# A change to a kernel

A Trainium2 kernel in raw Bass. Each change is traced through the code before it is run; then its result is given, and at the end why.

## The inputs

From the reference program:

~~~python
D_MODEL = 1024
BATCH = 1
SEQ = 256
DEPTH = 1
DEC_BATCH = 8
DEC_SEQ = 4
PAST_LEN = 1024
PAGE_SIZE = 128
SSD_HEADS = 16
SSD_HEAD_DIM = 64
SSD_WIDTH = SSD_HEADS * SSD_HEAD_DIM
SSD_GROUPS = 2
SSD_STATE = 128
SSD_CHUNK = 128
CONV_WIDTH = 4
CONV_CH = SSD_WIDTH + 2 * SSD_GROUPS * SSD_STATE
ATT_HEADS = 8
ATT_HEAD_DIM = 64
ATT_WIDTH = ATT_HEADS * ATT_HEAD_DIM
MOBA_BLOCK = 256
MOBA_TOPK = 3
MOBA_QBLOCK = 32
REL_BUCKETS = 32
REL_MAX_DIST = 128
MIX_WIDTH = SSD_WIDTH + ATT_WIDTH
SPLIT_IDX = [SSD_WIDTH, SSD_WIDTH + CONV_CH, SSD_WIDTH + CONV_CH + SSD_HEADS,
             SSD_WIDTH + CONV_CH + SSD_HEADS + ATT_WIDTH,
             SSD_WIDTH + CONV_CH + SSD_HEADS + 2 * ATT_WIDTH]
IN_PROJ = SSD_WIDTH + CONV_CH + SSD_HEADS + 3 * ATT_WIDTH
MEM_LEN = 256
CA_HEADS = 4
CA_HEAD_DIM = 128
CA_WIDTH = CA_HEADS * CA_HEAD_DIM
FF = 4 * D_MODEL
EPS = 1e-5
kernel_name = 'hymba_ssd_moba_memory_decoder_step'
~~~

The reference program's inputs, by name, type and shape:

~~~text
x_prompt: float32 [1, 256, 1024]
x_sample: float32 [8, 4, 1024]
cache_k: float32 [1, 80, 128, 8, 64]
cache_v: float32 [1, 80, 128, 8, 64]
cache_mem_k: float32 [1, 8, 256, 4, 128]
cache_mem_v: float32 [1, 8, 256, 4, 128]
state_conv: float32 [1, 8, 3, 1536]
state_ssm: float32 [1, 8, 16, 64, 128]
page_table: int32 [8, 8]
mem_prompt: float32 [1, 256, 1024]
norm_mix: float32 [1, 1024]
w_in: float32 [1, 1024, 4112]
conv_w: float32 [1, 4, 1536]
conv_b: float32 [1, 1536]
dt_bias: float32 [1, 16]
a_log: float32 [1, 16]
d_skip: float32 [1, 16]
ssd_norm: float32 [1, 1024]
rel_bias: float32 [32, 8]
w_out: float32 [1, 1536, 1024]
norm_ca: float32 [1, 1024]
norm_mem: float32 [1, 1024]
w_ca_q: float32 [1, 1024, 512]
w_ca_kv: float32 [1, 1024, 1024]
w_ca_o: float32 [1, 512, 1024]
norm_mlp: float32 [1, 1024]
w_up: float32 [1, 1024, 4096]
w_down: float32 [1, 4096, 1024]
norm_final: float32 [1024]
~~~

## The kernel

This version passes the check below. Parts that the changes do not touch are left out, as marked.

~~~python
import math
from contextlib import ExitStack
import numpy as np
import concourse.bass as bass
from concourse import mybir
F32 = mybir.dt.float32
I32 = mybir.dt.int32
ALU = mybir.AluOpType
ACT = mybir.ActivationFunctionType
AX = mybir.AxisListType
ds = bass.ds
P = 128
D = 1024
DT = D // P
NP_ = 256
NB, NI = 8, 4
NS = NB * NI
T = NP_ + NS
# ... lines 19 to 28 left out
NPAGE = PAST // PAGE
BUCKETS, MAXD = 32, 128
EPS = 1e-5
NEG = -1e30
SLOTS = 4
G = 2
GB = NB // G
XPAD = CW - 1 + NP_ + NB * (CW - 1 + NI)
XS = CW - 1 + NP_
IN_Z, IN_X, IN_DT, IN_Q, IN_K, IN_V = 0, 1024, 2560, 2576, 3088, 3600
TOKS = [(0, 128), (128, 128), (256, 32)]
TURN_BANKS, FEW_BANKS, SCORES = [2, 3, 6], [2, 3], 4
# ... lines 41 to 47 stand in the diff
                     ("conv_b", 12), ("conv_w", 48)):
    VEC[_name] = at
    at += _rows
VROWS = at
def bucket(n):
    half = BUCKETS // 2
    if n < half:
        return n
    return min(BUCKETS - 1, half + int(math.log(n / half) / math.log(MAXD / half) * (BUCKETS - half)))
def constants():
    f = np.float32
    k, j = np.arange(P)[:, None], np.arange(P)[None, :]
    c = {"ident": np.eye(P, dtype=f), "later": (k > j).astype(f), "upto": (k <= j).astype(f)}
# ... lines 61 to 68 left out
        for key in range(PAST):
# ... lines 70 to 93 left out
    c["pair_of"] = (h // 2 == np.arange(DT)[None, :]).astype(f)
    return c
def make_plan():
    seq = []
    def pair(kind, n):
        seq.append(("tile", kind, n, 0))
        seq.append(("tile", kind, n, 1))
    def tile(kind, n, half):
        seq.append(("tile", kind, n, half))
    def unit(*a):
        seq.append(("unit",) + a)
    def item(*a):
        seq.append(a)
    def keys(group, k, kind, n, between=None):
        item("kt", group, k, 0)
        tile(kind, n, 0)
        if between:
            seq.append(between)
        item("ks", group, k, 0)
        item("kt", group, k, 1)
        unit("K", group, k)
        tile(kind, n, 1)
        item("ks", group, k, 1)
# ... lines 117 to 124 stand in the diff
    item("memt", 2)
    item("memt", 3)
    item("qrep")
    keys(0, 0, "qk", 2, ("ss", "mem"))
    item("tab")
    keys(0, 1, "m", 0)
    keys(0, 2, "qk", 3)
    keys(0, 3, "m", 1)
    item("own", 0)
    pair("m", 2)
    keys(1, 0, "m", 3)
    item("norm", 0)
# ... lines 137 to 190 left out
    item("kvtok", 0, 2)
    item("yo", 0, 0)
    item("seg", 0, 2)
    item("yo", 0, 1)
    item("seg", 0, 3)
    item("yo", 0, 2)
    item("yo", 0, 3)
    item("sst", 0)
    item("kvtok", 2, 3)
    item("tok", 1)
    item("sums", 1)
    item("seg", 1, 0)
    item("seg", 1, 1)
    item("yo", 1, 0)
# ... lines 205 to 212 stand in the diff
    item("zsq", 2)
    item("sst", 1)
    item("zsq", 3)
    item("heads_in", "self")
# ... lines 217 to 232 stand in the diff
    item("head", "self", 4)
    unit("V", 1, 1)
    tile("oz", 1, 1)
    item("head", "self", 5)
    tile("oz", 2, 0)
    unit("V", 1, 2)
    item("head", "self", 6)
    tile("oz", 2, 1)
    item("head", "self", 7)
    unit("V", 1, 3)
    tile("oz", 3, 0)
    item("pvown", 1)
    item("heads_end", "self")
    tile("oz", 3, 1)
# ... lines 247 to 285 left out
NORM = {"x": 0, "mem": 1, "ssd": 2, "ca": 3, "mlp": 4}
# ... lines 287 to 289 left out
for s in SEQ:
    if s[0] == "tile":
        if s[3] == 0 and s[1] in WIDE and s[2] % 2:
            BLOCK[s[1:3]] = BLOCK[(s[1], s[2] - 1)]
        elif s[3] == 0:
            BLOCK[s[1:3]] = len(BLOCKS)
            BLOCKS.append(s[1:3])
# ... lines 297 to 311 left out
        for kind, name in HELD.items():
# ... lines 313 to 317 left out
    BANK[t] = 4 + t[2] if t[:2] == ("qk", 0) else len(BANK) % 2
    IN_BANK[t] = _last.get(BANK[t])
    _last[BANK[t]] = t
N_HEADS = {"self": H, "cross": CROSS}
HEAD0 = {"self": 0, "cross": H}
CHUNKS = [2, 0, 1]
PLACE = {q: p for p, q in enumerate(CHUNKS)}
def seg_no(q, hg):
    return 0 if q == 2 else 1 + 4 * q + hg
def last_out(q, hg):
    k = seg_no(q, hg) - 2
# ... lines 329 to 335 stand in the diff
    LAST_IN_BANK[b] = key
    if engine is None:
        engine = "act" if sum(1 for k in TURN_KEYS if k in FREELY) % 2 == 0 else "dve"
        FREELY.add(key)
    TURN[key] = len(TURN)
    EVICTOR[key] = engine
    PLACE_OF[key] = sum(1 for k in TURN_KEYS if EVICTOR[k] == engine) + 1
    TURN_KEYS.append(key)
FREELY, IN_SCORES, IN_UPDATES = set(), [], []
def plan_turns():
    turn("mix", "dve")
    for c in range(DT):
        turn(("x", c))
    for s in SEQ:
        if s[0] == "bias":
            BANKS_NOW[0] = MORE_BANKS
        if s == ("heads_in", "cross"):
            BANKS_NOW[0] = TURN_BANKS
# ... lines 354 to 360 stand in the diff
        elif s[0] == "vec":
            turn("vec", "dve")
        elif s[0] == "qrep":
            turn(("qrep", 0)), turn(("qrep", 1))
        elif s[0] == "ss":
            turn(s, "act"), FREELY.add(s)
        elif s[0] == "memt":
            turn(("mem", 2 * s[1]), "both"), turn(("mem", 2 * s[1] + 1), "both")
        elif s[0] == "tab":
            for i in range(4):
                turn(("tab", i), "dve")
        elif s[0] == "hist":
            turn("conv")
        elif s[0] == "kvtok":
            for g in range(*s[1:]):
                turn(("ktok", g)), turn(("vtok", g))
# ... lines 377 to 379 left out
        elif s[0] == "own":
            turn(s)
            if s[1] == 1:
                BANKS_NOW[0] = TURN_BANKS
# ... lines 384 to 438 left out
N_UP, N_PAIRS = FT // 2, DT // 2
# ... lines 440 to 446 left out
K_TILES = {"qk": 8, "v": 8, "z": 8, "x": 8, "m": 8, "oz": 8, "oa": 4, "caq": 8, "cao": 4}
def build(nc, I, O, scratch):
    ctx = ExitStack()
    with ctx:
# ... lines 451 to 454 left out
        ps = ctx.enter_context(nc.psum_tensor("ps", [P, 8, 512], F32))
        ident = sb("ident", [P, P])
# ... lines 457 to 460 left out
        head_rows, pair_of = sb("head_rows", [SH, P]), sb("pair_of", [SH, DT])
        vec_rows, vec = sb("vec_rows", [VROWS, P]), sb("vec", [P, VROWS])
# ... lines 463 to 465 left out
        small = sb("small", [P, 96])
        eps_t = sb("eps_t", [P, 1])
        wring = sb("wring", [P, SLOTS, 2048])
        wdt = sb("wdt", [P, DT, SH])
        big = sb("big", [P, 2 * 4096 + DT * T])
        kvring = big[:, 0:8192].rearrange("p (s b c n) -> p s b c n", s=2, b=GB, c=2)
        z = big[:, 8192:8192 + DT * T].rearrange("p (c t) -> p c t", c=DT)
        ff = big[:, 0:FT * T]
        hT, hw = sb("hT", [P, DT * T]), sb("hw", [P, DT, T])
        h3 = hT[:, :].rearrange("p (c t) -> p c t", c=DT)
# ... lines 476 to 486 left out
        sq, acc, rstd = sb("sq", [P, 2, T]), sb("acc", [P, 2, T]), sb("rstd", [P, T])
# ... lines 488 to 500 left out
        memw = tmp[:, xpad_at:xpad_at + 2048].rearrange("p (c t) -> p c t", c=DT)
# ... lines 502 to 507 left out
        mstage = part(1024).rearrange("p (s t) -> p s t", s=2)
# ... lines 509 to 530 left out
        ohT = sb("ohT", [P, 512])
        ebuf = ohT[:, :]
        at[0] = xpad_at
        biasP = part(4 * 384).rearrange("p (s k) -> p s k", s=4)
        PL = part(2 * 384).rearrange("p (s k) -> p s k", s=2)
        osb = part(512)
        osbs = [osb, ohT[:, :]]
        PTp = part(2 * 384).rearrange("p (s k) -> p s k", s=2)
        assert at[0] <= ssd_at
        SEEN = [slice(0, P), slice(P, 384)]
        PLc = tmp[:, xpad_at:xpad_at + 1024].rearrange("p (s q k) -> p s q k", s=2, q=2)
        PTc = tmp[:, xpad_at + 1024:xpad_at + 2048].rearrange("p (s m q) -> p s m q", s=2, m=2)
        PT = [qs[:, :, :, :].rearrange("p c b n -> p (c b n)")[:, P * c:P * c + P] for c in range(8)] + [PT8]
# ... lines 544 to 550 stand in the diff
        dts = [acc[0:SH, i, :] for i in range(2)] + [dts_rows[0:SH, i * T:(i + 1) * T] for i in range(4)]
        sums = sb("sums", [SH, NB + 1])
        psums = sb("psums", [SH, DT, NB + 1])
        dec = sb("dec", [P, DT, NB + 1])
        dtok = sb("dtok", [P, 32])
        ex = sb("ex", [P, 48])
        at[0] = ssd_at
        xKT = part(8 * 1024).rearrange("p (g c b t) -> p g c b t", g=G, c=4, b=GB)
        assert at[0] <= T_FREE - 140
        logit_x = tmp[:, 0:512].rearrange("p (g t) -> p g t", g=2)
        xPT = tmp[:, 512:1024].rearrange("p (g c t) -> p g c t", g=2, c=2)
        qzf = qz[:, :, :, :].rearrange("p s c t -> p (s c t)")
# ... lines 563 to 572 left out
        assert (DT // 2, HALF) == (4, 144)
# ... lines 574 to 581 left out
        zf = big[:, 8192:8192 + DT * T]
# ... lines 583 to 591 left out
        def sm(s, a, b):
            return small[:, 24 * s + a:24 * s + b]
        x_in = [sem(f"x_in{i}") for i in range(2)]
        ident_in, mix_in, vec_in, const_in = sem("ident_in"), sem("mix_in"), sem("vec_in"), sem("const_in")
# ... lines 596 to 604 left out
        hw_done, memw_done, zeros_made, qs_clear = sem("hw_done"), sem("memw_done"), sem("zeros_made"), sem("qs_clear")
# ... lines 606 to 614 left out
        kst_out = [sem(f"kst_out{i}") for i in range(5)]
# ... lines 616 to 622 left out
        p_scores, p_bound, p_exp, p_probs = sem("p_scores"), sem("p_bound"), sem("p_exp"), sem("p_probs")
        ff_done, reads_taken = sem("ff_done"), sem("reads_taken")
        fin_ps, fin_sq, fin_mul, fin_tot = sem("fin_ps"), sem("fin_sq"), sem("fin_mul"), sem("fin_tot")
        fin_root, fin_inv, y_dve, y_act, y_out = sem("fin_root"), sem("fin_inv"), sem("y_dve"), sem("y_act"), sem("y_out")
        ws_made, hs_made, fs_made, p1_made, relu_done = sem("ws_made"), sem("hs_made"), sem("fs_made"), sem("p1_made"), sem("relu_done")
        def bank(key):
            return TURN_BANK[key]
        def turned(e, key):
            if EVICTOR[key] == "both":
                e.wait_ge(sq_done, 8 * NORM["mem"] + key[1] + 1)
            else:
                e.wait_ge(turn_dve if EVICTOR[key] == "dve" else turn_act, PLACE_OF[key])
# ... lines 635 to 641 stand in the diff
        def in_ps(e, key):
            e.wait_ge(turn_ps, TURN[key] + 1)
        def kv_ready(e, unit):
            n = UNIT[unit]
            e.wait_ge(kv_in[n % 2], sum(KV_DMAS[m] * 16 for m in range(n % 2, n + 1, 2)))
            if SHARED[n]:
                e.wait_ge(kv_pool[n % 2], sum(KV_POOL[m] * 16 for m in range(n % 2, n + 1, 2)))
        def block_ready(e, key):
            g = BLOCK[key]
            e.wait_ge(landed[g % SLOTS], 16 * (g // SLOTS + 1))
        def tile_done(e, key):
            e.wait_ge(dense_out, EVICT[key] + 1)
# ... lines 654 to 671 left out
        w_in, w_kv = I["w_in"], I["w_ca_kv"]
        def block_source(kind, n):
            w, row, col = {"qk": (w_in, 0, IN_Q), "v": (w_in, 0, IN_V), "z": (w_in, 0, IN_Z), "x": (w_in, 0, IN_X),
                           "m": (w_kv, 0, 0), "oz": (I["w_out"], 0, 0), "oa": (I["w_out"], D, 0),
                           "caq": (I["w_ca_q"], 0, 0), "cao": (I["w_ca_o"], 0, 0)}[kind]
            k, width = K_TILES[kind], 512 if kind in WIDE else 256
            return w[row:row + k * P, col + 256 * n:col + 256 * n + width].rearrange("(k p) n -> p k n", p=P)
        fsum, ftot = small[:, 0:12].rearrange("p (g m) -> p g m", g=3), small[:, 12:15]
        froot, finv = small[:, 15:18], small[:, 18:21]
# ... lines 681 to 698 left out
        def load_pages(e, n, lo, hi, signal):
            u, cache = UNITS[n], I["cache_k"]
# ... lines 701 to 704 left out
        def load_values(e, n, w, signal):
            u, cache = UNITS[n], I["cache_v"]
# ... lines 707 to 713 left out
        def _(sp):
# ... lines 715 to 721 left out
            def load_unit(n):
# ... lines 723 to 726 left out
                    load_pages(sp, n, 0, NPAGE // 2 if SHARED[n] else NPAGE, kv_in)
                elif u[0] == "V":
                    for w in range(1 if SHARED[n] else 2):
                        load_values(sp, n, w, kv_in)
                elif u[0] in ("MK", "MV"):
                    cache = I["cache_mem_k"] if u[0] == "MK" else I["cache_mem_v"]
                    for b in range(GB):
                        sp.dma_start(dst[:, b], cache[u[1] * GB + b].rearrange("(c p) n -> p c n", p=P))\
                            .then_inc(kv_in[n % 2], 16)
                else:
                    for b in range(GB):
# ... lines 738 to 751 stand in the diff
                sp.dma_start(vec_rows[VEC[name]:VEC[name] + rows.shape[0], :], rows).then_inc(vec_in, 16)
            sp.dma_start(pages[0:1, :], I["page_table"].rearrange("b w -> (b w)").unsqueeze(0)).then_inc(pages_in, 16)
            load_block(1)
            sp.dma_start(memin, I["mem_prompt"].rearrange("(g p) n -> p g n", p=P)).then_inc(mem_in, 16)
            sp.wait_ge(pages_in, 16)
            load_unit(0)
            load_block(2)
            in_ps(sp, ("x", DT - 1))
            sp.dma_start(rb4[:, :], bass.AP(I["rel_bias"].tensor, 0, [[0, NI], [H, BUCKETS], [1, H]])).then_inc(tab_in, 16)
            sp.dma_start(rb_tab[:, :], I["rel_bias"]).then_inc(tab_in, 16)
            sp.dma_start(step_of[:, :], I["step_of"]).then_inc(tab_in, 16)
            sp.dma_start(oh_s, I["onehot_s"]).then_inc(tab_in, 16)
            sp.dma_start(oh_p, I["onehot_p"]).then_inc(tab_in, 16)
            sp.dma_start(mask_p, I["mask_p"]).then_inc(tab_in, 16)
            load_unit(1)
            load_block(3)
            sp.dma_start(cvin, I["state_conv"]).then_inc(cv_in, 16)
            for dst, name in ((place, "place"), (mask_own, "mask_own")):
                sp.dma_start(dst[:, :], I[name]).then_inc(own_in, 16)
            def load_constants():
                for dst, name in ((later, "later"), (upto, "upto"), (later_s, "later_s"), (upto_s, "upto_s"),
                                  (batch_of, "batch_of"), (head_rows, "head_rows"), (pair_of, "pair_of")):
                    sp.dma_start(dst[:, :], I[name]).then_inc(const_in, 16)
                for i, name in enumerate(("dt_bias", "a_log", "d_skip")):
                    sp.dma_start(hcol[:, i:i + 1], I[name].rearrange("(h o) -> h o", o=1)).then_inc(const_in, 16)
                sp.dma_start(wdt[:, :, :], w_in[:, IN_DT:IN_DT + SH].rearrange("(k p) n -> p k n", p=P))\
                    .then_inc(dtw_in, 16)
            up, down = I["w_up"], I["w_down"]
            def load_up(n):
                s = chunk_slot(n)
                sp.dma_start(wring[:, s, :].rearrange("p (k n) -> p k n", k=DT),
# ... lines 783 to 799 left out
            def load_down(m, j):
                s = chunk_slot(N_UP + 4 * m + j)
                sp.dma_start(wring[:, s, :].rearrange("p (k n) -> p k n", k=DT),
# ... lines 803 to 807 left out
            for n in range(N_UP, 2 * N_UP):
                chunk_done(sp, n - SLOTS)
                load_down(*divmod(n - N_UP, 4))
                if n == N_UP + SLOTS:
                    rows_stored(sp)
                    sp.dma_start(fnorm, I["norm_final"].rearrange("(o n) -> o n", o=1).broadcast_to([P, D]))\
                        .then_inc(fnorm_in, 16)
            for i in range(2):
                cols = slice(512 * i, 512 * i + 512)
                sp.wait_ge(y_dve, i + 1)
                sp.dma_start(O["y_prompt"][0:P, cols], yrow[0][:, cols]).then_inc(y_out, 16)
                sp.wait_ge(y_act, i + 1)
                sp.dma_start(O["y_prompt"][P:2 * P, cols], yrow[1][:, cols]).then_inc(y_out, 16)
# ... lines 821 to 824 left out
        def _(pool):
# ... lines 826 to 831 left out
            def store(dst, src, signal=stores):
                if signal is stores:
                    n_stores[0] += 16
                pool.dma_start(dst, src).then_inc(signal, 16)
            def add_squares(name, n):
                k = NORM[name]
                for c in range(DT):
# ... lines 839 to 841 left out
                    if c == 0:
                        if name == "ssd":
# ... lines 844 to 846 left out
                        pool.tensor_copy(a, sq[:, m % 2, 0:n]).then_inc(acc_done, 1)
                    else:
                        pool.wait_ge(acc_done, m)
                        pool.tensor_tensor(a, a, sq[:, m % 2, 0:n], ALU.add).then_inc(acc_done, 1)
            pool.memset(ones[:, :], 1.0).then_inc(zeros_made, 1)
            pool.memset(eps_t[:, :], EPS).then_inc(zeros_made, 1)
            pool.memset(qz[:, :, :, :], 0.0).then_inc(zeros_made, 1)
            pool.memset(qs[:, :, :, :], 0.0).then_inc(zeros_made, 1)
# ... lines 855 to 868 left out
            def store_states(h):
                src = kvring[:, UNIT[("ST", h)] % 2].rearrange("p b a (c n) -> p b (a c) n", n=SN)
                pool.wait_ge(up_done, 8 * h + 8)
                for b in range(GB):
                    store(O["sample_ssm"][h * GB + b].rearrange("(c p) n -> p c n", p=P), src[:, b], st_out[h])
            for s in SEQ:
                if s == ("memt", 0):
# ... lines 876 to 897 left out
                    pool.wait_ge(up_done, 16)
                    pool.wait_ge(rb_out, 16)
                    for x in range(4):
                        load_bias(x)
                elif s[0:2] == ("head", "self") and s[2] + 4 < H:
                    pool.wait_ge(p_bound, s[2] + 1)
                    load_bias(s[2] + 4)
                elif s[0] == "kvtok" or s[0] == "mtok":
                    outs = ((("ktok", "vtok"), ("prompt_k", "prompt_v"), vtok) if s[0] == "kvtok" else
                            (("mktok", "mvtok"), ("prompt_mem_k", "prompt_mem_v"), memvtok))
                    for g in range(*(s[1:] if s[0] == "kvtok" else (0, 2))):
# ... lines 909 to 915 stand in the diff
                elif s[0] == "hist":
                    in_ps(pool, ("mvtok", 1))
                    pool.memset(xpad[:, :, 0:CW - 1], 0.0).then_inc(zeros_made, 1)
                elif s == ("pvout", 1):
                    pool.wait_ge(pv_ps, 2)
                    pool.memset(qs[:, :, :, :], 0.0).then_inc(qs_clear, 1)
                elif s[0] == "cv":
                    pool.wait_ge(conv_done, XT)
                    pool.tensor_copy(cg[:, :, 0:3], xpad[:, :, NP_:NP_ + 3])
                    pool.tensor_copy(cg[:, :, 3:27].rearrange("p c (b r) -> p c b r", b=NB)[:, 0:6],
                                     xpad[:, 0:6, XS:XPAD].rearrange("p c (b r) -> p c b r", b=NB)[:, :, :, NI:NI + 3])
# ... lines 927 to 943 left out
                    store(O["prompt_conv"], cvo[0:3, :], cv_out)
                    store(O["sample_conv"], cvo[3:27, :], cv_out)
# ... lines 946 to 949 left out
                elif s == ("zsq", 0):
                    add_squares("ssd", T)
                elif s[0] == "sf":
                    for h in range(2):
                        turned(pool, ("sf", h))
                        store(O["prompt_ssm"][512 * h:512 * h + 512].rearrange("(c p) n -> p c n", p=P),
# ... lines 956 to 971 left out
            for done in kst_out:
# ... lines 973 to 976 left out
        def _(pe):
            def transposes(key, pieces):
                bank_free(pe, key)
                for in_, col in pieces:
                    r, c = in_.shape[0], math.prod(in_.shape[1:])
                    last = pe.transpose(ps[0:c, bank(key), col:col + r], in_, ident[0:r, 0:r])
                last.then_inc(turn_ps, 1)
            def transposes_in(key, pieces, n):
                bank_free(pe, key)
                for in_, col in pieces:
                    last = pe.transpose(ps[0:n, bank(key), col:col + P], in_, ident[:, :])
                last.then_inc(turn_ps, 1)
            def tile(kind, n, half):
                key, slot = (kind, n, half), BLOCK[(kind, n)] % SLOTS
                first = n == 0 and half == 0
                tile_bank_free(pe, key)
                block_ready(pe, (kind, n))
                wide, col = kind in WIDE, half * P + (256 * (n % 2) if kind in WIDE else 0)
                for k in range(K_TILES[kind]):
                    if first and kind == "oa":
                        if k == 0:
                            turned(pe, ("ohead", 1))
                        turned(pe, ("pv", "self", 2 * k)), turned(pe, ("pv", "self", 2 * k + 1))
                    elif first and kind == "cao":
                        if k == 0:
                            pe.wait_ge(scores_used, 4)
                            turned(pe, ("ohead", 3))
                        turned(pe, ("pv", "cross", k))
                    if first and kind == "qk":
                        pe.wait_ge(hw_done, k + 1)
                    elif first and kind == "caq":
                        pe.wait_ge(hw_done, 8 + k + 1)
                    elif first and kind == "m":
                        pe.wait_ge(memw_done, k + 1)
                    elif first and kind == "oz":
                        pe.wait_ge(z_scaled, k + 1)
                    if kind == "m":
                        rhs, width = memw[:, k, :], NP_
                    elif kind == "oz":
                        rhs, width = z[:, k, :], T
                    elif kind in ("oa", "cao"):
                        rhs, width = attT[:, k, :], T
                    else:
                        rhs, width = hw[:, k, :], T
                    at_ = k * (512 if wide else 256) + col
                    w = wring[:, slot, at_:at_ + P]
                    last = pe.matmul(ps[:, BANK[key], 0:width], w, rhs, start=(k == 0), stop=(k == K_TILES[kind] - 1))
                last.then_inc(dense_ps, 1)
            def key_steps(g, k, half):
                u = ("K", g, k)
# ... lines 1027 to 1033 stand in the diff
                for m in (2 * half, 2 * half + 1):
                    step = STEP[(u, m)]
                    pe.wait_ge(kt_made, step + 1)
                    for c in range(4):
                        for a in range(4):
                            r = slice(32 * a, 32 * a + 32)
                            last = pe.matmul(ps[32 * c:32 * c + 32, SCORES + a, 0:256], qw[r, k, 4 * m + c, :],
                                             KT_[r, step % 2, c, :], start=(k == 0 and m == 0), stop=(k == 3 and m == 3),
                                             tile_position=(32 * a, 32 * c))
                    last.then_inc(kt_used, 1)
            def memory_turns(g, c):
                u = ("MK", g)
# ... lines 1046 to 1139 left out
            def tokens(q):
# ... lines 1141 to 1147 left out
                for i in range(2):
                    last = pe.transpose(ps[:, bank(key), 16 * i:16 * i + 16],
                                        dts[i][:, off:off + n] if q < 2 else dts_rep[:, i, :], ident[0:SH, 0:SH])
# ... lines 1151 to 1246 left out
            pe.wait_ge(zeros_made, 1)
            for _ in range(WARM):
                pe.matmul(ps[:, 7, 0:P], ones[:, :], ones[:, :], start=True, stop=True)
            pe.wait_ge(ident_in, 16)
            pe.wait_ge(mix_in, 16)
            transposes("mix", [(vec_rows[0:DT, :], 0)])
            for c in range(DT):
                if c % 4 == 0:
                    pe.wait_ge(x_in[c // 4], 32)
                transposes(("x", c), [(xin[0:n, g, c * P:(c + 1) * P], off) for g, (off, n) in enumerate(TOKS)])
            for s in SEQ:
                if s[0] == "tile":
                    tile(*s[1:])
                elif s[0] == "vec":
                    pe.wait_ge(vec_in, 16 * 6)
                    transposes("vec", [(vec_rows[:, :], 0)])
# ... lines 1263 to 1275 left out
                elif s[0] == "memt":
# ... lines 1277 to 1292 left out
                elif s[0] == "ss":
                    k, n = NORM[s[1]], NP_ if s[1] == "mem" else T
                    pe.wait_ge(acc_done, 8 * k + 8)
                    pe.wait_ge(zeros_made, 4)
# ... lines 1297 to 1299 left out
                elif s[0] == "dt":
                    pe.wait_ge(dtw_in, 16)
                    tile_bank_free(pe, "dt")
                    for k in range(DT):
                        last = pe.matmul(ps[0:SH, BANK["dt"], 0:T], wdt[:, k, :], hw[:, k, :], start=(k == 0), stop=(k == DT - 1))
# ... lines 1305 to 1333 left out
                elif s[0] == "ys":
                    pe.wait_ge(ys_made, 1)
                    bank_free(pe, "ys")
                    for c in range(DT):
                        last = pe.transpose(ps[:, bank("ys"), c * NS:(c + 1) * NS], yo[:, c * P:(c + 1) * P],
                                            ident[0:NS, 0:NS])
# ... lines 1340 to 1360 left out
                elif s[0] in ("kvtok", "mtok"):
                    kv = s[0] == "kvtok"
                    tile_done(pe, ("v", 1, 1) if kv else ("m", 3, 1))
                    for g in range(*(s[1:] if kv else (0, 2))):
                        off, n = TOKS[g]
                        for name, src in ((("ktok", kT), ("vtok", vT)) if kv else (("mktok", memkT), ("mvtok", vTm))):
# ... lines 1367 to 1375 left out
                elif s[0] == "qrep":
                    tile_done(pe, ("qk", 1, 1))
                    for m in range(4):
# ... lines 1379 to 1381 left out
                        for a in range(4):
                            last = pe.matmul(ps[32 * a:32 * a + 32, bank(key), m % 2 * 256:m % 2 * 256 + 256],
                                             ident[:, 32 * m:32 * m + 32], qsf[:, 0:256], start=True, stop=True,
# ... lines 1385 to 1414 left out
            def fin_turn(m):
# ... lines 1416 to 1418 left out
                for g, (off, n) in enumerate(TOKS):
                    for j in range(2):
                        last = pe.transpose(fin_at(m, g)[:, j * P:(j + 1) * P], h3[:, 2 * m + j, off:off + n], ident[:, :])
# ... lines 1422 to 1424 left out
            for n in range(N_UP):
# ... lines 1426 to 1437 left out
                pe.wait_ge(hs_made, 1)
# ... lines 1439 to 1447 left out
                pe.wait_ge(hs_made, 2)
# ... lines 1449 to 1480 left out
        def turn_targets(key):
            kind = key if isinstance(key, str) else key[0]
            b = bank(key)
            if kind == "mix":
                return vec[:, 0:DT], ps[:, b, 0:DT]
            if kind == "vec":
                return vec[:, DT:VROWS], ps[:, b, DT:VROWS]
            if kind == "x":
                return h3[:, key[1], :], ps[:, b, 0:T]
            if kind == "tab":
                i = key[1]
                return (biasS[:, 512 * i:512 * i + 512], ps[:, b, :]) if i < 2 else (biasS[:, PAST:], ps[:, b, 0:NS])
            if isinstance(kind, tuple):
                u, c, w = key
                return xKT[:, u[1], c, 2 * w:2 * w + 2, :], ps[:, b, :].rearrange("p (b t) -> p b t", b=2)
            if kind == "qrep":
                i = key[1]
# ... lines 1498 to 1504 stand in the diff
            if kind == "own":
                return own_raw[:, :], ps[:, b, 0:NS]
            if kind == "probs":
                s, j = key[1:]
                if s >= 2:
                    return xPT[:, s % 2].rearrange("p c t -> p (c t)"), ps[:, b, 0:256]
                if j == 2:
                    return (PT8[0:NS, :].rearrange("p (b c e) -> p c b e", b=GB, c=4),
                            ps[0:NS, b, 0:P].rearrange("p (c b e) -> p c b e", b=GB, c=4))
                return [(qsf[:, 512 * j + P * t:512 * j + P * t + P].rearrange("p (b c e) -> p c b e", b=GB, c=4),
                         ps[:, b, P * t:P * t + P].rearrange("p (c b e) -> p c b e", b=GB, c=4)) for t in range(4)]
            if kind == "ohead":
                k, whole_, rows = key[1], ps[:, b, :], []
                lo = NP_ + 16 * (k % 2)
                for side in range(2 if k < 2 else 1):
                    r = slice(64 * side, 64 * side + 64) if k < 2 else slice(0, P)
# ... lines 1521 to 1523 left out
                    rows.append((attT[r, :, lo:lo + 16].rearrange("p c (b i) -> p c b i", b=GB), src))
# ... lines 1525 to 1543 left out
                if key[1] == "self":
                    return PTp[:, key[2] % 2, :], ps[:, b, 0:384]
                return PTc[:, key[2] % 2, :, :].rearrange("p m q -> p (m q)"), ps[:, b, :]
            if kind == "pv":
                x = key[2]
                if key[1] == "cross":
                    return attT[:, x, 0:NP_], ps[:, b, 0:NP_]
                r = slice(64 * (x % 2), 64 * (x % 2) + 64)
                return attT[r, x // 2, 0:NP_], ps[r, b, 0:NP_]
            raise KeyError(key)
        def target_free(e, key):
            kind = key if isinstance(key, str) else key[0]
# ... lines 1556 to 1563 stand in the diff
                in_ps(e, ("own", 1))
            elif kind == "own" and key[1] == 1:
                e.wait_ge(scores_used, 1)
            elif kind in ("dtok", "xtok", "btok") and PLACE[key[1]] == 1:
                in_ps(e, ("yd", 1))
                if kind == "btok":
                    e.wait_ge(bbd_made, 1)
            elif kind in ("dtok", "xtok", "btok") and PLACE[key[1]] == 2:
                in_ps(e, ("st", 0, 1))
            elif kind == "st" and key[1] == 0:
                e.wait_ge(cv_out, 32)
                in_ps(e, "ys")
# ... lines 1576 to 1580 left out
        def _(act):
# ... lines 1582 to 1586 left out
            def leave(key):
# ... lines 1588 to 1590 left out
                if key == "conv":
                    act.wait_ge(zeros_made, 5)
# ... lines 1593 to 1597 left out
                if key[0] == "ss":
# ... lines 1599 to 1601 left out
                    act.activation(rmem[:, :] if key[1] == "mem" else rstd[:, :], ps[:, bank(key), 0:n], ACT.Sqrt,
                                   bias=eps_t[:, 0:1], scale=1.0 / D).then_inc(turn_act, 1)
# ... lines 1604 to 1609 left out
            def square(name, c, src, n):
# ... lines 1611 to 1613 left out
                act.activation(sq[:, m % 2, 0:n], src, ACT.Square).then_inc(sq_done, 1)
# ... lines 1615 to 1647 left out
            def scan_sums(q):
                n = TOKS[q][1]
                if q == CHUNKS[0]:
                    in_ps(act, "dec")
                    cols = ps[:, bank("dec"), 0:72].rearrange("p (c b) -> p c b", b=9)
                    act.activation(dec[:, :, 0:NB], cols[:, :, 0:NB], ACT.Exp)
                    act.activation(dec[:, :, NB:NB + 1], cols[:, :, NB:NB + 1], ACT.Copy).then_inc(turn_act, 1)
# ... lines 1655 to 1671 left out
            def segment_exps(q, hg):
                n, k = TOKS[q][1], seg_no(q, hg)
                key = ("seg", q, hg)
                in_ps(act, key)
                if k:
                    in_ps(act, last_out(q, hg))
                act.activation(E4[0:n, k % 2, :], ps[0:n, bank(key), :], ACT.Exp).then_inc(turn_act, 1)
                if q == 1:
                    key = ("acb", hg)
                    in_ps(act, key)
                    if hg >= 2:
                        in_ps(act, ("y", 1, hg - 2))
                    else:
                        act.wait_ge(ys_made, 1)
# ... lines 1686 to 1691 stand in the diff
                    turned(act, ("x", c - 1))
                    square("x", c - 1, h3[:, c - 1, :], T)
            turned(act, ("x", DT - 1))
            square("x", DT - 1, h3[:, DT - 1, :], T)
            for s in SEQ:
                if s[0] == "mkt":
                    leave((("MK", s[1]), s[2], 0)), leave((("MK", s[1]), s[2], 1))
                elif s[0] == "qrep":
                    leave(("qrep", 0)), leave(("qrep", 1))
                elif s[0] == "hist":
                    leave("conv")
                elif s[0] == "ss":
                    leave(s)
                elif s[0] in ("kvtok", "mtok"):
                    for g in range(*(s[1:] if s[0] == "kvtok" else (0, 2))):
                        for name in (("ktok", "vtok") if s[0] == "kvtok" else ("mktok", "mvtok")):
                            leave((name, g))
                elif s[0] == "memt":
# ... lines 1710 to 1740 left out
                elif s[0] == "tok":
                    q = s[1]
                    if q == CHUNKS[0]:
                        for done in kst_out[3:]:
# ... lines 1745 to 1752 left out
                    segment_exps(*s[1:])
                elif s[0] == "stt":
                    for k in range(16):
                        leave(("state", k))
                elif s[0] == "yd":
                    leave(("yd", 0)), leave(("yd", 1))
                elif s[0] == "decay":
                    for k in range(*s[1:]):
                        decay(k)
                elif s[0] == "sst":
                    leave(("st", s[1], 0)), leave(("st", s[1], 1))
# ... lines 1764 to 1770 stand in the diff
                                       scale=vec[:, VEC["ssd_norm"] + c:VEC["ssd_norm"] + c + 1]).then_inc(z_scaled, 1)
                elif s[0] == "sf":
                    leave(("sf", 0)), leave(("sf", 1))
                elif s[0] == "probs":
                    for j in range(3 if s[1] < 2 else 1):
                        leave(s + (j,))
                elif s[0] == "rexp":
                    row_exps(s[1])
                elif s[0] == "pvout":
                    leave(("ohead", s[1]))
                elif s[0] == "tile" and s[1] in ("oa", "cao"):
# ... lines 1782 to 1816 left out
            act.activation(froot, ftot, ACT.Sqrt, bias=eps_t[:, 0:1], scale=1.0 / D).then_inc(fin_root, 1)
# ... lines 1818 to 1822 left out
        def _(dve):
# ... lines 1824 to 1830 left out
            def leave(key):
# ... lines 1832 to 1834 left out
                if key == "conv":
                    dve.wait_ge(zeros_made, 5)
# ... lines 1837 to 1848 left out
            def tile_out(kind, n, half):
# ... lines 1850 to 1853 left out
                if kind == "qk" and c < 4:
                    dve.wait_ge(zeros_made, 4)
                    sides = ((0, slice(0, 64)), (1, slice(64, 128)))
# ... lines 1857 to 1888 left out
                elif kind == "oz":
# ... lines 1890 to 1940 left out
                step(dve.tensor_tensor(sm(g, 8, 12), sm(g, 8, 12), sm(g, 4, 8), ALU.add))
                step(dve.tensor_reduce(sm(g, 13, 14), sm(g, 8, 13), AX.X, ALU.max))
                dve.tensor_scalar(sm(g, 14, 18), sm(g, 4, 8), sm(g, 13, 14), None, ALU.subtract)
                dve.tensor_scalar(sm(g, 18, 19), sm(g, 13, 14), -1.0, None, ALU.mult).then_inc(bounds_made, 1)
                dve.wait_ge(scores_used, g + 1)
            def cross_bounds(g):
                s = 2 + g
                dve.wait_ge(kt_used, 32 + 4 * (g + 1))
                step(dve.tensor_reduce(sm(s, 13, 14), ps[:, g, 0:256], AX.X, ALU.max))
                dve.tensor_scalar(sm(s, 14, 15), sm(s, 13, 14), -(P ** -0.5), None, ALU.mult).then_inc(bounds_made, 1)
            def take_result(s):
# ... lines 1952 to 1957 stand in the diff
                        dve.tensor_copy(osbs[1], ps[:, 7, :]).then_inc(pv_out, 1)
                    return
                dve.wait_ge(row_exp, s + 1)
                step(dve.reciprocal(sm(s, 9, 10), sm(s, 19, 20)))
                dve.wait_ge(v_used, 8 + s - 2 + 1)
                dve.tensor_scalar(osbs[s % 2], ps[:, PV_BANKS[s], :], sm(s, 9, 10), None, ALU.mult).then_inc(pv_out, 1)
            def normalize(s):
                dve.wait_ge(row_exp, s + 1)
                step(dve.tensor_reduce(sm(s, 8, 9), sm(s, 19, 24), AX.X, ALU.add))
                step(dve.reciprocal(sm(s, 9, 10), sm(s, 8, 9)))
                dve.tensor_scalar(logits[s], logits[s], sm(s, 9, 10), None, ALU.mult).then_inc(probs_made, 1)
# ... lines 1969 to 1997 left out
            def dt_rates():
# ... lines 1999 to 2007 left out
                dve.tensor_tensor(psums[:, :, :], spread(sums[:, :], [SH, DT, NB + 1], 1),
                                  spread(pair_of[:, :], [SH, DT, NB + 1], 2), ALU.mult).then_inc(dt_done, 1)
# ... lines 2010 to 2022 left out
            def scan_sums(q):
# ... lines 2024 to 2031 left out
                else:
                    for g in range(2):
                        r = slice(64 * g, 64 * g + 64)
# ... lines 2035 to 2092 left out
            def sample_gate():
# ... lines 2094 to 2096 left out
                for c in range(DT):
# ... lines 2098 to 2101 left out
                dve.tensor_tensor(z[:, :, NP_:T], z[:, :, NP_:T], heads(ybuf[:, 0, :], DT, n), ALU.mult)
# ... lines 2103 to 2170 left out
            def activation_sum(i, lo, hi):
                x = hw[:, :, :].rearrange("p (k o) t -> p k o t", o=2)[:, lo:hi]
                a, b = (x[:, :, 0, 0:HALF], x[:, :, 0, HALF:T]), (x[:, :, 1, 0:HALF], x[:, :, 1, HALF:T])
                t = [h[:, lo:hi, :] for h in hw_sums]
                y, x_ = ((a[1], a[0]), (b[1], t[0]), (b[1], a[1]), (b[0], t[1]))[i]
                return dve.tensor_tensor(t[i], y, x_, ALU.subtract)
            def early_sums(c):
                if c < 4:
                    if c == 0:
                        chunk_ready(dve, 1)
                    weight_sum(1, c)
                elif c == 5:
                    dve.wait_ge(hw_done, 16 + 6)
                    rows_stored(dve)
                    step(activation_sum(0, 0, 3))
# ... lines 2186 to 2200 stand in the diff
                if c < DT:
                    leave(("x", c))
                if c:
                    turned(dve, ("x", c - 1))
                    scale_tile(hw[:, c - 1, :], h3[:, c - 1, :], "norm_mix", c - 1, hw_done)
            for i, s in enumerate(SEQ):
                if s[0] == "tile":
                    if s[1:] == ("cao", 0, 0):
                        weight_sums(0)
                    if s[1:3] not in HELD:
                        tile_out(*s[1:])
                    if s[1] == "cao":
# ... lines 2213 to 2226 left out
                elif s[0] == "hist":
                    leave("conv")
                    dve.wait_ge(zeros_made, 5)
                    turned(dve, "conv")
                elif s[0] == "ss":
                    if s[1] != "ssd":
# ... lines 2233 to 2250 left out
                elif s[0] in ("kvtok", "mtok"):
                    for g in range(*(s[1:] if s[0] == "kvtok" else (0, 2))):
                        for name in (("ktok", "vtok") if s[0] == "kvtok" else ("mktok", "mvtok")):
                            leave((name, g))
                elif s[0] == "memt":
# ... lines 2256 to 2284 left out
                elif s[0] == "tok":
                    if s[1] == CHUNKS[0]:
                        for done in kst_out[3:]:
# ... lines 2288 to 2319 left out
                elif s[0] == "inv":
# ... lines 2321 to 2383 left out
            step(dve.memset(small[:, 0:12], 0.0))
# ... lines 2385 to 2412 left out
_FLAT = {"x_prompt": (NP_, D), "x_sample": (NS, D), "cache_k": (-1, PAGE, 512), "cache_v": (-1, PAGE, 512),
         "cache_mem_k": (NB, MEM, 512), "cache_mem_v": (NB, MEM, 512), "state_conv": (NB * 3, XT * P),
         "state_ssm": (NB, SH * SP_, SN), "page_table": (NB, NPAGE), "mem_prompt": (MEM, D), "norm_mix": (D,),
# ... lines 2416 to 2439 left out
~~~

## The check

Each version is built for the chip and then run in the instruction-level simulator with its race detector on. The run must end, and the outputs must be finite and agree with the reference within bounds. A version can fail by a data race, a semaphore race, a deadlock, NaN or inf, wrong values, a read of memory that it has not written, or a refusal by the build. The simulator fills memory that was never written with NaN and refuses most reads of bytes that still belong to an earlier tile. The race detector takes semaphore waits and drains, with what follows from them, as order. Queue order serves between TensorE's matmuls and transposes, except in the row-tile case below; on another engine it does not order a compute instruction's write after an earlier compute instruction's read, whatever the distance. It also counts as data races, when nothing orders them, two engines on one PSUM bank and 32-partition quadrant, reads included; two matmuls from different row tiles of one tiling mode into one bank and quadrant; and two Pool instructions in which different Q7 cores both read or both write the same 16 partitions, the cores being counted from each operand's start partition. A wait on an engine's compute instruction covers its earlier compute instructions. Most reads of SBUF or PSUM bytes last written under another tensor's name are refused, padding included.

## Change 1, to the kernel above

~~~diff
--- before.py
+++ after.py
@@ -41,7 +41,7 @@
 MORE_BANKS = [2, 3, 6, 4, 5]
 UP_BANKS = [4, 5, 7]
 UP_BANK = [4, 5, 4, 5] + [7, 4, 5] * 4
-WARM = 12
+WARM = 10
 PV_BANKS = [7, 7, 7, 1]
 VEC, at = {}, 0
 for _name, _rows in (("norm_mix", 8), ("norm_ca", 8), ("norm_mem", 8), ("norm_mlp", 8), ("ssd_norm", 8),
@@ -117,8 +117,8 @@
     tile("qk", 0, 0)
     item("vec")
     tile("qk", 0, 1)
+    item("memt", 0)
     item("ss", "x")
-    item("memt", 0)
     tile("qk", 1, 0)
     item("memt", 1)
     tile("qk", 1, 1)
@@ -205,8 +205,8 @@
     item("seg", 1, 2)
     item("yo", 1, 1)
     unit("V", 0, 2)
+    item("zsq", 0)
     item("seg", 1, 3)
-    item("zsq", 0)
     item("yo", 1, 2)
     item("zsq", 1)
     item("yo", 1, 3)
@@ -217,16 +217,16 @@
     unit("V", 0, 3)
     item("ss", "ssd")
     item("head", "self", 0)
-    item("inv", "ssd")
     item("pvown", 0)
     item("head", "self", 1)
     item("pvout", 0)
+    item("inv", "ssd")
     tile("oz", 0, 0)
     item("probs", 1)
     item("state")
     item("head", "self", 2)
+    tile("oz", 0, 1)
     item("sf")
-    tile("oz", 0, 1)
     unit("V", 1, 0)
     item("head", "self", 3)
     tile("oz", 1, 0)
@@ -329,7 +329,7 @@
     return ("yd", 1) if k <= 0 else ("y",) + divmod(k - 1, 4)
 TURN_KEYS, EVICTOR, PLACE_OF = [], {}, {}
 TURN_BANK, BEFORE_IN_BANK, LAST_IN_BANK = {}, {}, {}
-BANKS_NOW = [TURN_BANKS]
+BANKS_NOW = [[2, 3, 6, 7]]
 def turn(key, engine=None):
     b = min(BANKS_NOW[0], key=lambda k: TURN.get(LAST_IN_BANK.get(k), -1))
     TURN_BANK[key], BEFORE_IN_BANK[key] = b, LAST_IN_BANK.get(b)
@@ -354,7 +354,7 @@
             IN_UPDATES.extend(LAST_IN_BANK[b] for b in UP_BANKS[:2])
         if s == ("kt", 0, 0, 0):
             BANKS_NOW[0] = FEW_BANKS
-            IN_SCORES.append(LAST_IN_BANK[6])
+            IN_SCORES.extend(LAST_IN_BANK[b] for b in (6, 7))
         if s[0] == "mkt":
             u = ("MK", s[1])
             turn((u, s[2], 0), "act"), turn((u, s[2], 1), "act" if s[1] == 0 else "dve")
@@ -544,7 +544,7 @@
         qsf = qs[:, :, :, :].rearrange("p c b n -> p (c b n)")
         zpart = vv[:, :]
         mx = sb("mx", [P, 2, 8])
-        stage = [sq[:, :, :].rearrange("p s t -> p (s t)")[:, 0:512], ohT[:, :]]
+        stage = [sq[:, :, :].rearrange("p s t -> p (s t)")[:, 0:512], ohT[:, :], osb]
         sqf, accf = (ap[:, :, :].rearrange("p s t -> p (s t)") for ap in (sq, acc))
         sfo = E4[:, :, :].rearrange("p s t -> p (s t)")
         xin = xcf[:, 0:3072].rearrange("p (g n) -> p g n", g=3)
@@ -635,7 +635,7 @@
         def bank_free(e, key):
             if BEFORE_IN_BANK[key]:
                 turned(e, BEFORE_IN_BANK[key])
-            elif bank(key) in UP_BANKS:
+            elif bank(key) in UP_BANKS[:2]:
                 e.wait_ge(up_done, 16)
             if key == AFTER_SCORES:
                 e.wait_ge(scores_used, 2)
@@ -738,14 +738,10 @@
                         sp.dma_start(dst[:, b].rearrange("p a (c n) -> p (a c) n", n=SN),
                                      I["state_ssm"][u[1] * GB + b].rearrange("(c p) n -> p c n", p=P))\
                             .then_inc(kv_in[n % 2], 16)
-            sp.dma_start(ident[:, :], I["ident"]).then_inc(ident_in, 16)
             for i in range(2):
                 cols = slice(512 * i, 512 * i + 512)
                 sp.dma_start(xin[:, 0:2, cols], I["x_prompt"].rearrange("(g p) n -> p g n", p=P)[:, :, cols])\
                     .then_inc(x_in[i], 16)
-                sp.dma_start(xin[0:NS, 2, cols], I["x_sample"][:, cols]).then_inc(x_in[i], 16)
-                if i == 0:
-                    sp.dma_start(vec_rows[0:DT, :], I["norm_mix"].rearrange("(r n) -> r n", n=P)).then_inc(mix_in, 16)
             load_block(0)
             for name in ("norm_ca", "norm_mem", "norm_mlp", "ssd_norm", "conv_b", "conv_w"):
                 rows = I[name].rearrange("(r n) -> r n", n=P)
@@ -909,7 +905,7 @@
                         off, n = TOKS[g]
                         kd, vd = (O[x][off:off + n] if g < 2 else O["sample" + x[6:]] for x in outs[1])
                         turned(pool, (outs[0][0], g))
-                        store(kd, stage[g % 2][0:n, :] if s[0] == "kvtok" else mstage[0:n, g],
+                        store(kd, stage[g][0:n, :] if s[0] == "kvtok" else mstage[0:n, g],
                               kst_out[g if s[0] == "kvtok" else 3 + g])
                         turned(pool, (outs[0][1], g))
                         store(vd, outs[2][0:n, g, :])
@@ -1027,7 +1023,8 @@
                 if half == 0:
                     pe.wait_ge(qw_made, GB * g + k + 1)
                     if k == 0 and g == 0:
-                        turned(pe, IN_SCORES[0])
+                        for key in IN_SCORES:
+                            turned(pe, key)
                         tile_done(pe, ("qk", 0, 1))
                     elif k == 0:
                         pe.wait_ge(scores_used, 1)
@@ -1498,7 +1495,7 @@
                 return qrep[:, 8 * i:8 * i + 8, :, :].rearrange("p k b e -> p (k b e)"), ps[:, b, :]
             if kind in ("ktok", "mktok"):
                 n = TOKS[key[1]][1]
-                return (stage[key[1] % 2][0:n, :] if kind == "ktok" else mstage[0:n, key[1], :]), ps[0:n, b, :]
+                return (stage[key[1]][0:n, :] if kind == "ktok" else mstage[0:n, key[1], :]), ps[0:n, b, :]
             if kind in ("vtok", "mvtok"):
                 n = TOKS[key[1]][1]
                 return (vtok if kind == "vtok" else memvtok)[0:n, key[1], :], ps[0:n, b, :]
@@ -1556,8 +1553,6 @@
             if isinstance(kind, tuple):
                 e.wait_ge(cv_out, 32)
                 e.wait_ge(sf_out, 32)
-            elif kind == "ktok" and key[1] == 2:
-                e.wait_ge(kst_out[0], 16)
             elif kind == "probs" and key[1] == 1:
                 e.wait_ge(pv_out, key[1])
             elif kind == "probs" and key[1] == 0:
@@ -1686,6 +1681,14 @@
                     act.activation(CS[:, hg % 2, :], ps[:, bank(key), :], ACT.Exp).then_inc(turn_act, 1)
                 if q < 2 and hg + 2 < 4:
                     rhs(q, hg + 2)
+            act.dma_start(ident[:, :], I["ident"]).then_inc(ident_in, 16)
+            for i in range(2):
+                cols = slice(512 * i, 512 * i + 512)
+                act.dma_start(xin[0:NS, 2, cols], I["x_sample"][:, cols]).then_inc(x_in[i], 16)
+                if i == 0:
+                    act.dma_start(vec_rows[0:DT, :], I["norm_mix"].rearrange("(r n) -> r n", n=P)).then_inc(mix_in, 16)
+            act.wait_ge(zeros_made, 2)
+            act.activation(small[:, 95:96], eps_t[:, :], ACT.Sqrt)
             for c in range(DT):
                 leave(("x", c))
                 if c:
@@ -1764,7 +1767,6 @@
                 elif s[0] == "zsq":
                     act.wait_ge(y_used, 4 + s[1] + 1)
                     act.wait_ge(kst_out[0], 16)
-                    act.wait_ge(kst_out[2], 16)
                     for c in (2 * s[1], 2 * s[1] + 1):
                         square("ssd", c, z[:, c, :], T)
                         act.activation(z[:, c, :], z[:, c, :], ACT.Copy,
@@ -1952,6 +1954,7 @@
                 if s < 2:
                     dve.wait_ge(pv_ps, s + 1)
                     if s == 0:
+                        dve.wait_ge(kst_out[2], 16)
                         dve.tensor_tensor(osb, ps[:, 7, :], qsf[:, 0:512], ALU.add).then_inc(pv_out, 1)
                     else:
                         dve.wait_ge(kst_out[1], 16)
@@ -2186,15 +2189,13 @@
                     step(activation_sum(1, 0, 3))
                 elif c == 6:
                     dve.wait_ge(hw_done, 16 + 7)
-                    activation_sum(2, 0, 3)
-                    activation_sum(3, 0, 3)
                     step(activation_sum(0, 3, 4))
                 elif c == 7:
                     dve.wait_ge(hw_done, 16 + 8)
                     activation_sum(1, 3, 4).then_inc(hs_made, 1)
                     dve.wait_ge(hs_made, 1)
-                    activation_sum(2, 3, 4)
-                    activation_sum(3, 3, 4).then_inc(hs_made, 1)
+                    activation_sum(2, 0, 4)
+                    activation_sum(3, 0, 4).then_inc(hs_made, 1)
             leave("mix")
             turned(dve, "mix")
             for c in range(DT + 1):
~~~

### Trace

1. Hunks in order.
 - `WARM` goes from 12 to 10: PE matmuls into bank 7.
 - `make_plan`: `memt 0` ahead of `ss x`; `zsq 0` ahead of `seg 1 3`; `inv ssd` after `pvout 0`; `oz 0 1` ahead of `sf`.
 - `BANKS_NOW` starts as [2, 3, 6, 7]; `IN_SCORES` holds the last keys of 6 and 7; `bank_free` tests `UP_BANKS[:2]`; `key_steps` waits on every key in `IN_SCORES`.
 - `stage` gains `osb`; ktok uses `stage[g]`; a `kst_out[0]` wait leaves `target_free`; a `kst_out[2]` wait moves from ACT `zsq` to DVE `take_result(0)`.
 - Loads of ident, x_sample and norm_mix move from SP to ACT; ACT gains a Sqrt into `small[:, 95:96]`.
 - `early_sums` does sums 2 and 3 once, over 0:4, at c == 7.

2. Bank rotation. Does bank 7 start without a stuck wait? `turn` takes the bank with the oldest last key: mix 2, x0 3, x1 6, x2 7, x3 2, x4 3, x5 6, x6 7, x7 2, vec 3, mem0 6, mem1 7, ss 2, mem2 3, mem3 6, mem4 7, mem5 2, mem6 3, mem7 6, qrep0 7, qrep1 2. This assumes no further key in the few left-out plan lines. Key x2 has no predecessor in bank 7. Under the old test it would wait `up_done` 16 and hang; `elif bank(key) in UP_BANKS[:2]` now covers only 4 and 5. The warm matmuls also write bank 7, but they and the x2 transposes are both on PE and all start at partition 0, so queue order serves. The reader waits for `turn_ps`.

3. Is bank 7 drained before the scores? Scores use `SCORES + a`, banks 4 to 7. At `kt 0 0 0`, `IN_SCORES.extend(... for b in (6, 7))` records mem7 and qrep0. At g = 0, k = 0, half = 0, PE waits on both, and on `tile_done` of qk 0 1 for banks 4 and 5. For mem7, `turned` takes the "both" arm: `sq_done` ≥ 8 + 7 + 1 = 16, the same test `bank_free` applies whenever a mem key is the predecessor. qrep0 has an ordinary place on one engine. Both are issued before `ks 0 0 0` and need nothing after it. From then on `FEW_BANKS`, `TURN_BANKS` and `MORE_BANKS` never name 7, so no later turn meets `PV_BANKS` or `UP_BANK` there. On return to `TURN_BANKS`, bank 6 still has the oldest key, so its first new key stays the one after the scores. The line setting `AFTER_SCORES` is left out.

4. `memt 0` before `ss x`. Could an engine count out of step? `plan_turns`, PE, ACT, DVE and Pool all walk the same `SEQ`, so `TURN` and `PLACE_OF` follow the new order. "both" keys are not in `FREELY`, and `ss` is added to it without changing its count relative to later keys, so engine alternation is unchanged. mem squares are m = 8 and 9; `sq_done` counts stay in order, since `ss` raises `turn_act` only. The x squares came before the loop, and Pool's additions for x need nothing from `ss`. `vec` still precedes `memt 0`, so norm_mem is there. No cycle appears; the bodies of `memt` are left out.

5. `zsq 0` before `seg 1 3`. ACT waits `y_used` ≥ 5. With four per chunk, the fifth is `yo 1 0`, listed before `seg 1 2`. PE reaches `yo 1 0` before `seg 1 3`, and its exps for (1, 0) were issued earlier on ACT, so no producer sits behind this wait. Could Pool's ssd start hold ACT? Its special wait is left out, but ACT writes only c = 0 and 1, two `sq` slots, after eight mem squares; of Pool's additions, those slots need the mem ones only. Nothing printed closes a loop.

6. `inv ssd` and `oz 0 1`. `head 1`, `pvown 0` and `pvout 0` use `osb` and `attT` in the printed lines, not `rstd`. `oz 0 0` is still after `inv`. Order among tiles is unchanged, so `BANK`, `EVICT` and ring slots hold. `sf` moves after one tile on each engine alike; its stores still follow `turned(pool, ("sf", h))`.

7. `stage[2] = osb`: the riskiest place. `osb` starts at xpad_at + 4·384 + 2·384 = xpad_at + 2304 and runs to 2816. If `xpad` starts at xpad_at, as the name says, it is 12 × 315 = 3780 long, and `osb` lies over channels 7 and 8. Are the conv reads and Pool's `cv` copies over when ktok 2 is written?
 - `kvtok 2 3` follows `sst 0`. `leave(("st", 0, 0))` and `leave(("st", 0, 1))` pass through `target_free`: `e.wait_ge(cv_out, 32)`.
 - `cv_out` 32 means both stores of `cvo` landed, thus Pool's copies out of `xpad`, which wait `conv_done` XT, are done. The two st keys, if they alternate freely, put that wait on both ACT and DVE ahead of ktok 2. `in_ps(e, "ys")` and PE order point the same way.
 - Other tenants: `biasP` is [0, 1536), `PL` [1536, 2304), `PTp` from 2816; cross `PTc` ends at 2048. None of these overlaps. All are slices of `tmp`, so no other tensor name is involved.

8. After the write: Pool stores ktok 2 with `kst_out[2]`, one increment of 16; the value store uses `stores`. The next writer is `take_result(0)` on DVE, now behind `dve.wait_ge(kst_out[2], 16)`. That store needs only `kvtok 2 3`, which Pool reaches before `zsq 0`. With ktok 2 out of `sq`, ACT needs only `kst_out[0]` before the squares, which remains; `ohT` keeps its `kst_out[1]` wait. The removed `target_free` wait guarded `stage[0]` reuse, which is gone. List length 3 suits g = 0..2; the mem path still uses `mstage`.

9. Loads on ACT. `x_in[i]` gets 16 from SP and 16 from ACT; PE waits for 32, the full sum, which cannot be met early. The DMA page of the Trainium skill says only the full count means landed, and that is what is awaited. `ident_in` and `mix_in` have one DMA each. The parts of `xin` and `vec_rows` that are loaded do not overlap between queues; the `vec` transpose also has `mix_in` behind it on PE.

10. The Sqrt: `act.wait_ge(zeros_made, 2)`; the first two increments are the `ones` and `eps_t` memsets, and a wait covers earlier Pool instructions, so `eps_t` is written. Input [P, 1], output [P, 1], SBUF on both sides: legal. Column 95 is `sm(3, 23, 24)`; for s ≥ 2 the printed uses stop at column 20 of the group. Nothing reads it.

11. `early_sums`. Sum 0 over 0:3 and sum 1 over 0:3 are stepped at c = 5; sum 0 over 3:4 reads chunk 6 after `hw_done` 23. At c = 7, sum 1 over 3:4 increments `hs_made` to 1, DVE waits for it, then sum 2 (b1 − a1) and sum 3 (b0 − t1) run over 0:4 with all of t1 complete. The last increments to 2, covering both. PE at `hs_made` 1 could not use whole t2 or t3 earlier either, since their last quarter came after it. Shapes [P, 4, 144] agree.

12. Weighing: no fault found. The riskiest new access is ktok 2 into `osb` over the old `xpad`; `e.wait_ge(cv_out, 32)` closes it before, and the moved `kst_out[2]` wait closes it after. The residual doubt is left-out lines that might use that stretch of `tmp` or the Pool wait at `zsq 0`. A pass is forecast.

Verdict before the run: it passes the check (chance of passing: 83 in 100).

### Result

The version passed the check. It also gave the right result on a Trainium2 chip.

## Why change 1 passed

A near version deadlocked:

~~~text
DeadlockException: Deadlock detected!
simulate(): machine quiescent with 29 timeline(s) still parked — deadlock:
  core 0 I-1049: parked on SemWait { wait: SyncWait { sync_type: semaphore, id: 131, ant_name: Some("sq_done"), wait_mode: sem_ge_imm, wait_value: Some(2), wait_reg: None }, receive_overhead_ns: 8 }
  core 0 I-1740: parked on SemWait { wait: SyncWait { sync_type: semaphore, id: 183, ant_name: Some("up_done"), wait_mode: sem_ge_imm, wait_value: Some(16), wait_reg: None }, receive_overhead_ns: 29 }
[cut]
~~~

From that version to this one:

~~~diff
--- before.py
+++ after.py
@@ -636,5 +636,5 @@
             if BEFORE_IN_BANK[key]:
                 turned(e, BEFORE_IN_BANK[key])
-            elif bank(key) in UP_BANKS:
+            elif bank(key) in UP_BANKS[:2]:
                 e.wait_ge(up_done, 16)
             if key == AFTER_SCORES:
~~~

The riskiest place is bank 7's entry into the early rotation, `BANKS_NOW = [[2, 3, 6, 7]]`. Keys go mix 2, ("x", 0) 3, ("x", 1) 6, ("x", 2) 7, so ("x", 2) has no predecessor and `bank_free` takes its `elif`. `UP_BANKS` is [4, 5, 7], so the older test makes PE wait there for `up_done` 16, before its `SEQ` loop and so long before the sample-state updates, for which `store_states` waits on `up_done`, can run. `UP_BANKS[:2]` leaves 4 and 5 only.

The near version's run shows this. I-1740, parked on `up_done` 16, is likely PE at ("x", 2). ACT must then stop in `leave(("x", 2))`: it evicts that key and squares ("x", 1) only afterwards. So `sq_done` stays at 1, and I-1049, waiting for 2, is likely Pool's next addition. The message does not name the engines and is cut.

The rule that decides comes from the code: a wait placed before the work that leads to its own increment never ends.

Skipping the wait is safe. Bank 7's only earlier writers here are the warm matmuls, also on PE, and before the scores `for key in IN_SCORES: turned(pe, key)` drains banks 6 and 7. The version with the narrowed test passed the simulator and gave the right result on the chip.

The trace in hindsight. Step 2 decided it: it found ("x", 2) without a predecessor in bank 7 and said the old test "would wait `up_done` 16 and hang", which the near version's run bears out. 

Step 5's y count, additions and special wait, step 4's `memt` bodies and step 3's `AFTER_SCORES` rested on left-out lines. So did step 7's start of `xpad` and alternation of the st keys, and step 10's "Nothing reads it": `normalize` reads `sm(s, 19, 24)`, which would include column 95 for s = 3, and its calls are not printed. The pass settles these doubts for the simulator as outcomes; the chip's right result is reported separately.

To carry over. When a PSUM bank is added to an early rotation, find the first key in it and check which fallback wait that key takes, and whether that wait's increments come only after it.
